# A change to a kernel

A Trainium2 kernel in raw Bass. Each change is traced through the code before it is run; then its result is given, and at the end why.

## The inputs

From the reference program:

~~~python
D_MODEL = 1024
BATCH = 1
SEQ = 256
DEPTH = 2
N_A_LAYERS = DEPTH // 2
N_B_LAYERS = DEPTH - N_A_LAYERS
RMS_EPS = 1e-6
GATED_NORM_EPS = 1e-5
SSM_EXPAND = 2
SSM_D_INNER = SSM_EXPAND * D_MODEL
SSM_HEAD_DIM = 64
SSM_N_HEADS = SSM_D_INNER // SSM_HEAD_DIM
SSM_N_GROUPS = 8
SSM_D_STATE = 128
SSM_CONV = 4
SSM_CHUNK = 128
SSM_CONV_DIM = SSM_D_INNER + 2 * SSM_N_GROUPS * SSM_D_STATE
SSM_IN_DIM = SSM_D_INNER + SSM_CONV_DIM + SSM_N_HEADS
ATT_PATTERNS = ((128, 1), (512, 4), (2048, 16))
ATT_N_GROUPS = len(ATT_PATTERNS)
ATT_HEAD_DIM = 128
ATT_HEADS_PER_GROUP = 8
ATT_KV_HEADS_PER_GROUP = 2
ATT_Q_DIM = ATT_N_GROUPS * ATT_HEADS_PER_GROUP * ATT_HEAD_DIM
ATT_KV_DIM = ATT_N_GROUPS * ATT_KV_HEADS_PER_GROUP * ATT_HEAD_DIM
ATT_OUT_DIM = ATT_HEADS_PER_GROUP * ATT_HEAD_DIM
ROPE_DIM = ATT_HEAD_DIM // 4
ROPE_THETA = 500000.0
FFN_DIM = 2816
FFN_CONV = 3
CHUNK = 64
RET_HEADS = 4
RET_QK_DIM = 256
RET_V_DIM = 512
RET_QK_W = RET_HEADS * RET_QK_DIM
def setup_inputs(seed=0):
    out = dict(first_inputs(seed))
    for name, value in second_inputs(seed + 1).items():
        if name != "x":
            out[name + "_2"] = value
    return out
def setup_inputs(seed=0):
    import zlib
    import numpy as np
    out = dict(_drawn_inputs(seed))
    spreads = {}
    factors = {'ssm_conv_b': 2.733,
     'ssm_d': 5.885,
     'ssm_norm': 3.941,
     'kv_norm': 8.0,
     'b_norm': 8.0,
     'ffn_norm': 3.376,
     'b_gate_2': 8.0,
     'ret_gn_g_2': 6.129,
     'conv_ln_g_2': 5.001,
     'conv_ln_b_2': 5.593,
     'b_conv_out_2': 3.33,
     'norm_xattn_g_2': 8.0,
     'norm_mem_g_2': 8.0,
     'norm_ffn_g_2': 2.776,
     'ffn_dw_b_2': 4.089,
     'norm_final_g_2': 2.842}
    for name, (base, spread) in spreads.items():
        noise = np.random.default_rng([zlib.crc32(name.encode()), seed]).standard_normal(out[name].shape)
        drawn = base * np.exp(spread * noise) if base else spread * noise
        out[name] = __import__('jax').numpy.asarray(drawn.astype(out[name].dtype))
    for name, factor in factors.items():
        out[name] = (out[name] * factor).astype(out[name].dtype)
    return out
~~~

## The kernel

This version passes the check below. Parts that the changes do not touch are left out, as marked.

~~~python
from contextlib import ExitStack, contextmanager
import numpy as np
import concourse.bass as bass
import concourse.mybir as mybir
F32 = mybir.dt.float32
F32R = mybir.dt.float32r
I32 = mybir.dt.int32
ACT = mybir.ActivationFunctionType
ALU = mybir.AluOpType
AX_X = mybir.AxisListType.X
P = 128
T = 256
TT = T // P
D = 1024
DC = D // P
SSM_IN = 2048
SSM_C = SSM_IN // P
HEADS_S, HEAD_S = 32, 64
# ... lines 19 to 26 left out
ROPE = 32
# ... lines 28 to 33 left out
NORM_PIECES = 4
# ... lines 35 to 43 left out
CONV_AT, MIX_AT, MEM_AT, XN_AT, HEADS_AT, RET_AT, MIXER_AT, LATE_AT = 0, DC, 22, 0, DC, 6, 22, 22
# ... lines 45 to 47 left out
def segments():
    s = [("xbc", "feat", DC, 16, 0), ("z", "feat", DC, 8, 0), ("ssm_out", "deep", SSM_C, 8, DC)]
    s += [("up_a", "feat", DC, FC, 0), ("down", "pair", FC // 2, 16, DC)]
    s += [("att_k", "feat", DC, 3, 0), ("att_v", "tok", DC, 3, DC), ("att_q", "feat", DC, 12, 2 * DC)]
    s += [("att_o", "feat", DC, 4, 0)]
    s += [("up_a", "feat", DC, FC, 0), ("down", "pair", FC // 2, 16, DC)]
    for _ in range(LAYERS2):
        s += [("glu", "feat", DC, 8, MIXER_AT), ("ret_q", "feat", DC, 4, MIXER_AT), ("ret_k", "feat", DC, 4, MIXER_AT),
              ("ret_v", "tok_pair", DC // 2, 8, MIXER_AT), ("ret_g", "feat", DC, 8, MIXER_AT),
              ("gates", "feat", DC, 8, MIXER_AT), ("ret_out", "deep", 16, 8, RET_AT), ("mem_k", "feat", DC, 4, MEM_AT), ("conv_out", "feat", DC, 4, CONV_AT),
# ... lines 58 to 61 left out
class Seg:
    def __init__(self, name, kind, nk, units, chunk0, base, at):
        self.name, self.kind, self.nk, self.units, self.chunk0 = name, kind, nk, units, chunk0
        self.base, self.at = base, at
        self.size = NARROW if kind == "pair" else WIDE
def plan():
    segs, base, rows = [], 0, {WIDE: 0, NARROW: 0}
    for name, kind, nk, units, chunk0 in segments():
        s = Seg(name, kind, nk, units, chunk0, base, 0)
# ... lines 71 to 78 left out
        n, first = 0, s.base + s.peel
# ... lines 80 to 100 left out
class Engine:
# ... lines 102 to 110 left out
    def passed(self, sem, n):
        self.seen[sem] = self.seen.get(sem, 0) + n
# ... lines 113 to 119 left out
        before = dict(self.seen)
# ... lines 121 to 128 left out
    def sweep(self, seg, body, steps=None):
        for u in range(seg.peel):
            body(u, u)
        first = seg.peel
# ... lines 133 to 139 left out
def build(nc, dram):
# ... lines 141 to 143 left out
    elsewhere = (base_of("att_o")[0] + 2,)
    col, ncol = column_names()
    with ExitStack() as ctx:
# ... lines 147 to 158 left out
        in_hi, in_lo = in_both[:, :, 0], in_both[:, :, 1]
# ... lines 160 to 170 left out
        ARENA = 14400
# ... lines 172 to 182 left out
        xn = view(ARENA - 2048, DC, T)
# ... lines 184 to 263 left out
        inh_ready = sem("inh_ready")
        in_ready = sem("in_ready")
# ... lines 266 to 342 left out
        def walk():
# ... lines 344 to 349 left out
            take.next = lambda: left[0]
            return take
        n = NORM_PIECES
        pieces = [("norm", n), ("groups", GROUPS_S), ("norm", n), ("hid", FC)]
        pieces += [("norms", 2 * n), ("heads", ATT_H), ("norm", n), ("hid", FC)]
        pieces += LAYERS2 * [("norm", n), ("ret", 8), ("memory", n), ("conv", 2), ("mix", 4), ("xheads", XH),
                             ("norm", n), ("hid", FC)]
        piece, made, count = {}, {}, {"all": 0, "vector": 0, "pool": 0}
        for name, n in pieces:
            maker = "pool" if name in ("groups", "hid", "ret", "mix") else "vector"
            piece.setdefault(name, []).append(count["all"])
# ... lines 361 to 375 left out
        def unit_bank(seg, j):
            return acc[(seg.base + j) % (2 if seg.name == "att_q" else 4)]
        def slots(first, n):
            at = first % IN_CHUNKS
            return slice(at, at + n)
# ... lines 381 to 389 left out
        def stages(*first_stack, second):
            for stage in first_stack:
                stage()
            for l in range(LAYERS2):
                for stage in second(l):
                    stage()
# ... lines 396 to 402 left out
        def _(sp):
# ... lines 404 to 421 left out
            def rows(g):
# ... lines 423 to 430 left out
                for half in range(2):
                    sp.dma_start(e_off[g % 3][half * HEAD_S:(half + 1) * HEAD_S].rearrange("p (c l) -> p c l", c=2),
                                 src[1:2].rearrange("a (c k l) -> a k c l", c=2, k=2)[:, half].broadcast_to([HEAD_S, 2, P])
# ... lines 434 to 455 left out
            for s in segs:
# ... lines 457 to 460 left out
                if s.name == "up_a" and layer == 0 and s.base < 50:
# ... lines 462 to 471 left out
        def _(pe):
# ... lines 473 to 475 left out
            def parts(name, nth, n, each, low, per=1, first=0):
                high, made_low = piece[name][nth] + first, made[name][nth] + first
                return [(range(each * p, each * (p + 1)), high + per * (p + 1), low, made_low + per * (p + 1)) for p in range(n)]
            def units(name, second_half=None, after=None, needs=None, bank=None, within=None, early=None, early_at=0, stats=None, wide_tail=False):
# ... lines 480 to 484 left out
                def body(u, j):
# ... lines 486 to 498 left out
                    elif seg.name in ("up_a", "up_b") and j >= TWO_FROM:
# ... lines 500 to 503 left out
                    if seg.name == "att_q" and j >= 2:
# ... lines 505 to 507 left out
                    def product(m, k, w, moving, start=False, stop=False):
                        first = early_at if early is not None and j < EARLY else seg.chunk0
# ... lines 510 to 516 left out
                    if seg.name in ("up_a", "up_b") and TWO_FROM <= j < TWO_TO:
                        banks = two_banks(seg, j)
                        def both_inputs(m, ks):
                            for k in ks:
                                ins = mm(banks[m][:], hi[:, k, m * P:(m + 1) * P], in_both[:, seg.chunk0 + k].rearrange("p a l -> p (a l)"),
# ... lines 522 to 525 left out
                        for m in range(2):
                            for k in range(nk):
                                mm(banks[m][:, 0:T], lo[:, k, m * P:(m + 1) * P], in_hi[:, seg.chunk0 + k, :], start=False, stop=False)
                        for m in range(2):
                            last = both_inputs(m, range(1, nk))
                    elif side_by_side(seg.name, j, seg.units):
                        begins, ends = not (pair and j % 2), not pair or j % 2 == 1
                        def both_parts(ks):
                            for k in ks:
                                first = seg.chunk0 - (22 if seg.name == "ssm_out" and k >= 14 else 0)
# ... lines 536 to 543 left out
                        for k in range(nk):
                            if pair and j % 2 and k == nk - 3:
                                pe.wait_ge(gin_ready, second_half)
                            last = product(0, k, lo, in_hi)
                        if ends:
                            last = both_parts(range(1 if begins else 0, nk))
                    elif early == -1 and j == 0:
                        for m in range(tiles):
                            for k in range(nk):
# ... lines 553 to 561 left out
                                product(m, k, hi, in_hi, start=k == 0)
                            for k in range(nk):
                                if m == 0:
                                    pe.wait_ge(early_lo, k + 1)
                                product(m, k, hi, in_lo)
                            for k in range(nk):
# ... lines 568 to 571 left out
                                last = product(m, k, lo, in_hi, stop=k == nk - 1)
                    elif early is not None and j < EARLY:
                        for m in range(tiles):
                            for k in range(nk):
                                if j == 0 and m == 0:
                                    pe.wait_ge(early_hi, DC * (early + 1) + k + 1)
                                product(m, k, hi, in_hi, start=k == 0)
                                product(m, k, lo, in_hi)
                            for k in range(nk):
                                if j == 0 and m == 0:
                                    pe.wait_ge(early_lo, DC * (early + 1) + k + 1)
                                last = product(m, k, hi, in_lo, stop=k == nk - 1)
# ... lines 584 to 588 left out
                            if j == EARLY - 1 and m == 0 and early == -1:
                                pe.wait_ge(ssm_in, 16 * 3)
                                pe.wait_ge(val_ready, NORM_PIECES)
                                dt_products(0)
                    elif needs and j == (0 if early is None else EARLY):
                        for m in range(tiles):
                            for chunks, high, _, _ in needs:
                                if m == 0:
                                    pe.wait_ge(inh_ready, high)
                                for k in chunks:
                                    product(m, k, hi, in_hi, start=k == 0)
                                    product(m, k, lo, in_hi)
                            for chunks, _, low_sem, low in needs:
                                if m == 0:
                                    pe.wait_ge(low_sem, low)
                                for k in chunks:
                                    last = product(m, k, hi, in_lo, stop=k == nk - 1)
                    else:
                        for m in range(tiles):
                            for k in range(nk):
                                if pair and j % 2 and k == nk - 3:
                                    pe.wait_ge(gin_ready, second_half)
                                product(m, k, hi, in_hi, start=k == 0 and not (halves and j % 2))
                                product(m, k, hi, in_lo)
                                last = product(m, k, lo, in_hi, stop=k == nk - 1 and not (halves and j % 2 == 0))
# ... lines 614 to 618 left out
                def groups(u, pieces):
# ... lines 620 to 625 left out
                    for ready, signal in ((0, 1), (2, 3)):
                        for piece_of in pieces:
                            pe.wait_ge(inh_ready if ready == 0 else piece_of[2], piece_of[signal])
                            for k in piece_of[0]:
                                c = seg.chunk0 + k - (22 if k >= 14 else 0)
                                out = acc[g % 4][:, 0:T]
                                if ready == 0:
                                    mm(out, hi[:, k, :], in_hi[:, c, :], start=k == 0, stop=False)
                                    mm(out, lo[:, k, :], in_hi[:, c, :], start=False, stop=False)
                                else:
                                    last = mm(out, hi[:, k, :], in_lo[:, c, :], start=False, stop=k == nk - 1)
# ... lines 637 to 639 left out
            def some_chunks(seg, u, ks, back, high, low, low_sem=in_ready):
# ... lines 641 to 646 left out
                pe.wait_ge(inh_ready, high)
                pe.wait_ge(low_sem, low)
                for m in range(2):
                    out, at = acc[g % 4][:, m * T:(m + 1) * T], slice(m * P, (m + 1) * P)
                    for k in ks:
                        c = seg.chunk0 + k
                        mm(out, hi[:, k, at], in_hi[:, c, :], start=k == 0 and m == 0, stop=False)
                        mm(out, hi[:, k, at], in_lo[:, c, :], start=False, stop=False)
                        last = mm(out, lo[:, k, at], in_hi[:, c, :], start=False, stop=k == DC - 1 and m == 1)
# ... lines 656 to 684 left out
            def ssd_second(g):
# ... lines 686 to 690 left out
                for t in range(TT):
                    for h in range(4):
                        c, half = h // 2, h % 2 * HEAD_S
                        last = mm(pC[half:half + HEAD_S, (2 * c + t) * P:(2 * c + t + 1) * P], xdt[:, t, h, :],
# ... lines 695 to 719 left out
            def dt_products(t):
                for k in range(DC):
                    last = mm(pB[:, t * HEADS_S:(t + 1) * HEADS_S], xn[:, k, t * P:(t + 1) * P], w_dt[:, k, :],
# ... lines 723 to 727 left out
            def mamba():
# ... lines 729 to 762 left out
                E.passed(in_ready, NORM_PIECES)
                project("xbc", after=first_half, needs=parts("norm", 0, NORM_PIECES, DC // NORM_PIECES, in_ready),
                        early=-1, early_at=DC)
                E.passed(silu_ready, 16)
                project("z", after=second_half, within=within_second)
                early_groups = parts("groups", 0, 4, 2, gin_ready)
                late_groups = parts("groups", 0, GROUPS_S, 2, gin_ready)[4:7] + [
                    (range(14, 16), piece["groups"][0] + GROUPS_S, group_low, 1)]
# ... lines 771 to 778 left out
                E.passed(gin_ready, GROUPS_S - 1)
                E.passed(y_ready, GROUPS_S)
# ... lines 781 to 784 left out
            def ffn(name, nth, early):
                def run():
                    E.passed(in_ready, NORM_PIECES)
                    project(name, needs=parts("norm", nth, NORM_PIECES, DC // NORM_PIECES, in_ready),
                            early=early, early_at=LATE_AT, stats=norm_stats, wide_tail=early > 0)
                    E.wait(gin_ready, FC // 2)
                    E.passed(gin_ready, FC // 2)
                    project("down", E.seen[gin_ready], after=memory_stats if early == 0 else None)
                return run
# ... lines 794 to 808 left out
            def att_turn(h):
                pe.wait_ge(pn_v, 2 * h + 2)
                if h:
                    pe.wait_ge(pt_a, 3 * h)
                    if h >= 2 or h % 2 == 0:
                        pe.wait_ge(in_ready, made["heads"][0] + (h if h == 7 else h - h % 2))
# ... lines 815 to 820 left out
            def att_out(h, beside):
                pe.wait_ge(pt_a, 3 * h + (4 if beside else 3))
                if h:
                    pe.wait_ge(in_ready, made["heads"][0] + h)
# ... lines 825 to 831 left out
            def attention():
                E.passed(in_ready, NORM_PIECES)
                project("att_k", early=1, stats=norm_stats)
                project("att_v", needs=parts("norms", 0, NORM_PIECES, DC // NORM_PIECES, in_ready))
                E.passed(in_ready, NORM_PIECES)
                def heads(u, j):
                    if j in turns_at:
                        att_turn(turns_at[j])
                    if j in scores_at:
                        att_scores(scores_at[j])
                    if j in outs_at:
                        att_out(outs_at[j], j in turns_at)
                project("att_q", after=heads, needs=parts("norms", 0, NORM_PIECES, DC // NORM_PIECES, in_ready, first=NORM_PIECES))
                seg, unit, _ = units("att_o")
                def some(u, ks):
                    some_chunks(seg, u, ks, 1, piece["heads"][0] + ks[-1] + 1, made["heads"][0] + ks[-1] + 1)
                some(0, (0, 1))
                att_scores(6)
                att_out(5, False)
                some(0, (2, 3))
                att_scores(7)
                some(0, (4,))
                att_turn(6)
                some(0, (5,))
                some(1, (0, 1))
                att_out(6, False)
                some(1, (2,))
                att_turn(7)
                some(1, (3,))
                some(0, (6,))
                att_out(7, False)
                some(1, (4, 5))
                some(0, (7,))
                some(1, (6, 7))
                E.passed(in_ready, ATT_H)
                for u in range(2, seg.units):
                    unit(u, u)
# ... lines 869 to 895 left out
            def mixer(l):
                def run():
                    E.passed(in_ready, NORM_PIECES)
                    project("glu", needs=parts("norm", 3 + 2 * l, NORM_PIECES, DC // NORM_PIECES, in_ready),
# ... lines 900 to 927 left out
                    E.wait(in_ready, NORM_PIECES)
                    project("mem_k")
                    E.wait(in_ready, 2)
                    project("conv_out")
                    E.passed(gin_ready, 4)
                    seg, unit, _ = units("mix")
                    def some(u, ks):
                        n = ks[-1] // 2 + 1
                        some_chunks(seg, u, ks, 3, piece["mix"][l] + n, made["mix"][l] + n, gin_ready)
# ... lines 937 to 961 left out
            def x_out(l, h):
# ... lines 963 to 966 left out
                if h >= 2:
                    pe.wait_ge(in_ready, made["xheads"][l] + h - 1)
# ... lines 969 to 974 left out
            def cross(l):
                def run():
# ... lines 977 to 992 left out
                    def some(u, ks):
                        some_chunks(seg, u, ks, 3, piece["xheads"][l] + ks[-1] // 2 + 1, made["xheads"][l] + ks[-1] // 2 + 1)
# ... lines 995 to 1001 left out
                    E.passed(in_ready, XH)
# ... lines 1003 to 1005 left out
            ffn_b = lambda l: ffn("up_b", 4 + 2 * l, 5 + 3 * l)
            stages(mamba, ffn("up_a", 1, 0), attention, ffn("up_a", 2, 2), second=lambda l: (mixer(l), cross(l), ffn_b(l)))
# ... lines 1008 to 1017 left out
        def _(dve):
# ... lines 1019 to 1022 left out
            def split(u, seg, j):
# ... lines 1024 to 1028 left out
                tt(w_lo[g % RAW][:, 0:n], raw[g % RAW][:, 0:n], w_hi[g % HI][:, 0:n], ALU.subtract).then_inc(lo_ready, 1)
# ... lines 1030 to 1088 left out
            def residual(name, nth=None, gain=None, at=0, twice=False, beside=None, final=False):
# ... lines 1090 to 1097 left out
                def early_parts(c, n):
                    for m in range(n):
                        ts(in_hi[:, bass.ds(c + (at + m), 1), :], x[:, bass.ds(c + m, 1), :], column(c, m), None, ALU.mult
                           ).then_inc(early_hi, 1)
                    for m in range(n):
                        dve.wait_ge(early_hi, c + (DC * (nth + 1) + m + 1))
                        stt(out=in_lo[:, bass.ds(c + (at + m), 1), :], in0=x[:, bass.ds(c + m, 1), :], scalar=column(c, m),
                            in1=in_hi[:, bass.ds(c + (at + m), 1), :], op0=ALU.mult, op1=ALU.subtract).then_inc(early_lo, 1)
# ... lines 1106 to 1176 left out
                E.passed(sum_ready, 1 + DC)
# ... lines 1178 to 1180 left out
            def residual_pairs(name, nth, gain, at):
# ... lines 1182 to 1185 left out
                    dve.wait_ge(unit_done, seg.base + u + 1)
                    bank = acc[(seg.base + u) % 4]
                    for m in range(2):
                        c = x[:, 2 * u + m, :]
                        ins = tt(c, bank[:, m * T:(m + 1) * T], c, ALU.add)
                        E.mark(ins) if m == 0 else ins.then_inc(acc_free, 1)
                def low(u):
                    for c in (2 * u, 2 * u + 1):
                        dve.wait_ge(early_hi, DC * (nth + 1) + c + 1)
                        stt(out=in_lo[:, at + c, :], in0=x[:, c, :], scalar=wcol(gain, c), in1=in_hi[:, at + c, :],
                            op0=ALU.mult, op1=ALU.subtract).then_inc(early_lo, 1)
                def sums_of(u):
                    E.wait(square_a)
                    for m in range(2):
                        dve.wait_ge(sum_ready, 2 * u + (sums + 1 + m))
                        tt(ssum, ssum, sq2[:, m, :], ALU.add).then_inc(sum_ready, 1)
                if seg.base + 2 not in elsewhere:
                    split(2, seg, 2)
                add(0)
                add(1)
                split(3, seg, 3)
                low(0)
                low(1)
                sums_of(0)
                sums_of(1)
                split(4, seg, 4)
                add(2)
                low(2)
                sums_of(2)
                add(3)
                dve.wait_ge(acc_free, seg.base + 4)
                for c in (6, 7):
                    ts(in_hi[:, at + c, :], x[:, c, :], wcol(gain, c), None, ALU.mult).then_inc(early_hi, 1)
                low(3)
                sums_of(3)
                split(5, seg, 5)
                E.passed(sum_ready, 1 + DC)
                dve.wait_ge(acc_free, seg.base + seg.units)
                dve.wait_ge(sum_ready, E.seen[sum_ready])
            def squares(src, c):
                tt(sq[:, c:c + 2, :], src[:, c:c + 2, :], src[:, c:c + 2, :], ALU.mult).then_inc(sq_ready, 1)
            def reciprocal_std(out):
                E.wait(std_ready)
                E.mark(recip(out, std[:]))
                E.settle()
            def scaled(name, src, r, out, signal, chunks=range(DC)):
                for c in chunks:
                    column = two_gain[:, c:c + 1] if name is None else wcol(name, c)
                    ins = stt(out=out[:, c, :], in0=src[:, c, :], scalar=column, in1=r[:], op0=ALU.mult, op1=ALU.mult)
                    if c % (DC // NORM_PIECES) == DC // NORM_PIECES - 1:
                        ins.then_inc(signal, 1)
                    else:
                        E.mark(ins)
            def low_parts(src, chunk0, pieces, each, first=0):
                for n in range(first, pieces):
                    E.wait(inh_ready)
                    cs_ = slots(chunk0 + n * each, each)
# ... lines 1243 to 1257 stand in the diff
                banks = banks_of(u)
                for late in range(1, SSM_TAPS):
                    for m in range(2):
                        w = wcol("ssm_conv_w", chunks[m] * SSM_TAPS + SSM_TAPS - 1 - late)
                        if late > 1:
                            E.settle(1)
                        o = cv[u % 3][:, m, late:T]
                        ins = stt(out=o, in0=banks[m][:, 0:T - late], scalar=w, in1=o, op0=ALU.mult, op1=ALU.add)
                        E.mark(ins) if late < SSM_TAPS - 1 or m == 0 else ins.then_inc(acc_free, 1)
            def dt_first():
                dve.wait_ge(ssm_in, 16 * 3)
                dve.wait_ge(dt_mm, 1)
                tt(dt_raw, pB[:, 0:64].rearrange("p (t h) -> p t h", t=TT), dtb.unsqueeze(1).broadcast_to([P, TT, HEADS_S]),
                   ALU.add).then_inc(dt_v, 1)
            def dt_second():
                flat = lambda v: v.rearrange("p t h -> p (t h)")
                dve.wait_ge(dt_a, 1)
                ts(flat(dt_one), flat(dt_exp), 1.0, None, ALU.add).then_inc(dt_v, 1)
                dve.wait_ge(dt_v, 2)
                E.mark(ts(flat(dt_fix), flat(dt_one), -1.0, None, ALU.add))
                E.settle()
                E.mark(tt(dt_fix, dt_exp, dt_fix, ALU.subtract))
                E.mark(recip(flat(dt), flat(dt_one)))
                E.settle()
                E.mark(tt(dt_fix, dt_fix, dt, ALU.mult))
            def dt_third():
                dve.wait_ge(dt_a, 2)
                E.settle()
                E.mark(stt(out=dt, in0=dt_raw, scalar=0.0, in1=dt_log, op0=ALU.max, op1=ALU.add))
                E.settle()
                E.mark(tt(dt, dt, dt_fix, ALU.add))
                E.settle()
                stt(out=adt, in0=dt, scalar=-1.0, in1=ea.unsqueeze(1).broadcast_to([P, TT, HEADS_S]),
                    op0=ALU.mult, op1=ALU.mult).then_inc(dt_v, 1)
            def ssd_in(g):
                hs = slice(4 * g, 4 * g + 4)
                dve.wait_ge(ssd_tr, g + 1)
                if g:
                    dve.wait_ge(ydiag_mm, g)
                E.mark(tt(xdt, pA[:].rearrange("p (t h d) -> p t h d", t=TT, h=4),
                          dt[:, :, hs].unsqueeze(3).broadcast_to([P, TT, 4, HEAD_S]), ALU.mult))
                E.settle()
                if g == 0:
                    dve.wait_ge(dt_a, 3)
                E.mark(tt(xw, xdt[:, 0], dec_st[:, hs].unsqueeze(2).broadcast_to([P, 4, HEAD_S]), ALU.mult))
            def ssd_product(g):
                dve.wait_ge(dec_a, g + 1)
                dve.wait_ge(copy_a, g + 1)
                cb = pB[:, P:3 * P].rearrange("p (t l) -> p t l", t=TT)
                tt(seg_m[g % 2], seg_m[g % 2], cb.unsqueeze(2).broadcast_to([P, TT, 4, P]), ALU.mult).then_inc(m_v, 1)
            def ssd_inner(g):
                dve.wait_ge(ydiag_mm, g + 1)
                for c in range(2):
                    y = xbc[:, 2 * g + c, :]
                    E.mark(stt(out=y, in0=y, scalar=wcol("ssm_d", 2 * g + c), in1=pC[:, c * T:(c + 1) * T],
                               op0=ALU.mult, op1=ALU.add))
# ... lines 1314 to 1342 left out
            def mamba():
                nc.vector.memset(ones[:], 1.0).then_inc(ones_in, 1)
                dve.wait_ge(cols_in, 16)
                def first_split(half):
                    at = slice(half * WIDE // 2, (half + 1) * WIDE // 2)
                    if half == 0:
# ... lines 1349 to 1351 left out
                    tt(w_lo[0][:, at], raw[0][:, at], w_hi[0][:, at], ALU.subtract).then_inc(lo_ready if half else half_lo, 1)
                for i in range(DC // 2):
                    dve.wait_ge(x_in[i], 16)
                    for c in (2 * i, 2 * i + 1):
                        ts(in_hi[:, DC + c, :], x[:, c, :], wcol("a_norm", c), None, ALU.mult).then_inc(early_hi, 1)
                    for c in (2 * i, 2 * i + 1):
                        dve.wait_ge(early_hi, c + 1)
                        stt(out=in_lo[:, DC + c, :], in0=x[:, c, :], scalar=wcol("a_norm", c), in1=in_hi[:, DC + c, :],
                            op0=ALU.mult, op1=ALU.subtract).then_inc(early_lo, 1)
# ... lines 1361 to 1369 left out
                scaled("a_norm", x, rstd, xn, val_ready)
                scale_unit(xbc_seg, -1, 0)
                low_parts(xn, 0, NORM_PIECES // 2, DC // NORM_PIECES)
                scale_unit(xbc_seg, -1, 1)
                low_parts(xn, 0, NORM_PIECES, DC // NORM_PIECES, first=NORM_PIECES // 2)
# ... lines 1375 to 1413 left out
                E.passed(silu_ready, 16 + GROUPS_S)
# ... lines 1415 to 1443 left out
                dve.wait_ge(inh_ready, piece["groups"][0] + GROUPS_S)
                tt(in_lo[:, 0:2, :], xbc[:, 14:16, :], in_hi[:, 0:2, :], ALU.subtract).then_inc(group_low, 1)
                E.passed(inh_ready, GROUPS_S)
# ... lines 1447 to 1457 left out
            def ffn_a(layer):
                def run():
                    nth = 2 * layer
                    norm(f"ffn_norm{layer}", nth)
                    hid0 = made["hid"][layer]
                    conv, seg = f"ffn_conv{layer}", take("up_a")
# ... lines 1464 to 1509 left out
                    E.passed(silu_ready, FC)
                    E.passed(inh_ready, FC)
# ... lines 1512 to 1519 left out
            def ffn_b(l):
                def run():
                    norm(f"f_norm{l}", 5 + 3 * l)
# ... lines 1523 to 1555 left out
                    for u in range(TWO_FROM, TWO_TO):
# ... lines 1557 to 1559 left out
                        E.passed(silu_ready, 1)
# ... lines 1561 to 1566 left out
                    E.passed(inh_ready, FC)
# ... lines 1568 to 1589 left out
            def att_low(h):
                dve.wait_ge(inh_ready, piece["heads"][0] + h + 1)
                tt(in_lo[:, h, :], turn_z[:, 0:T], in_hi[:, h, :], ALU.subtract).then_inc(in_ready, 1)
# ... lines 1593 to 1600 left out
            def attention():
                norm("kv_norm", 1, DC)
                project("att_k", nth=1)
                dve.wait_ge(tab_in, 16)
                def queries(u, j, banks):
                    if j == 0:
                        dve.wait_ge(in_ready, made["norms"][0] + NORM_PIECES)
                        scaled("b_norm", x, rstd, xn, val_ready)
                    if j == 1:
                        low_parts(xn, 2 * DC, NORM_PIECES, DC // NORM_PIECES)
# ... lines 1611 to 1613 left out
                project("att_v", None, queries)
                seg = take("att_q")
# ... lines 1616 to 1641 left out
                split(2, take.next(), 2)
                att_low(6)
                att_low(7)
                E.passed(inh_ready, ATT_H)
                nc.vector.tensor_copy(small[:, 8:9], tables[:, 640:641]).then_inc(tab_free, 1)
                residual_pairs("att_o", 2, "ffn_norm1", LATE_AT)
# ... lines 1648 to 1671 left out
            def rotary(u, j, banks):
# ... lines 1673 to 1681 left out
                E.mark(tt(qk[:, bass.ds(u, 1), o, :], rt[:, 0:1, :], rt[:, 3:4, :], ALU.subtract))
# ... lines 1683 to 1726 left out
            def mixer(l):
                def run():
                    norm(f"mix_norm{l}" if l else None, 3 + 3 * l, MIXER_AT)
# ... lines 1730 to 1770 left out
                    E.passed(inh_ready, 8)
                    def conv_end(u, j, banks):
# ... lines 1773 to 1787 left out
                        if j == 5:
                            low_parts(mem_t, MEM_AT, NORM_PIECES, DC // NORM_PIECES)
# ... lines 1790 to 1795 left out
                    def normed(u, j, banks):
                        if j in (1, 2):
                            low_parts(cvo[:, 4 * j - 4:], CONV_AT + 4 * j - 4, 1, 4)
# ... lines 1799 to 1811 left out
                    E.passed(inh_ready, 4)
# ... lines 1813 to 1831 left out
            def x_low(l, h):
                dve.wait_ge(inh_ready, piece["xheads"][l] + h + 1)
                at = HEADS_AT + 2 * h
                tt(in_lo[:, at:at + 2, :], (pD, pB)[h % 2][:].rearrange("p (c l) -> p c l", c=2), in_hi[:, at:at + 2, :], ALU.subtract
                   ).then_inc(in_ready, 1)
            def cross(l):
                def run():
# ... lines 1839 to 1861 left out
                    E.passed(inh_ready, XH)
# ... lines 1863 to 1872 left out
            stages(mamba, ffn_a(0), attention, ffn_a(1), second=lambda l: (mixer(l), cross(l), ffn_b(l)))
            finish()
        @block.scalar
        def _(act):
# ... lines 1877 to 1925 left out
            def high_parts(src, chunk0, pieces, each, ready=None):
                for n in range(pieces):
                    if ready is not None:
                        E.wait(ready)
                    copy(in_hi[:, slots(chunk0 + n * each, each), :], src[:, n * each:(n + 1) * each, :]
                         ).then_inc(inh_ready, 1)
            def norm(chunk0=0, roots=norm_root):
                seg = take.next()
# ... lines 1934 to 1936 left out
                high_parts(xn, chunk0, NORM_PIECES, DC // NORM_PIECES, val_ready)
# ... lines 1938 to 1942 left out
            def residual(name, nth, gain, at):
                seg = take(name)
                def high(u):
                    act.wait_ge(acc_free, seg.base + u + 1)
                    for c in (2 * u, 2 * u + 1):
                        fn(in_hi[:, at + c, :], x[:, c, :], ACT.Copy, scale=wcol(gain, c)).then_inc(early_hi, 1)
# ... lines 1949 to 2016 left out
            def group_high(g):
                act.wait_ge(scaled_v, g + 1)
                at = DC + 2 * g if g < 7 else 0
                copy(in_hi[:, at:at + 2, :], xbc[:, 2 * g:2 * g + 2, :]).then_inc(inh_ready, 1)
            def mamba():
# ... lines 2022 to 2035 left out
                high_parts(xn, 0, NORM_PIECES, DC // NORM_PIECES, val_ready)
# ... lines 2037 to 2054 left out
                def tap(u):
# ... lines 2056 to 2058 left out
                    if u == 2:
                        act.wait_ge(in_ready, NORM_PIECES)
# ... lines 2061 to 2142 left out
                E.passed(y_ready, GROUPS_S)
                act.wait_ge(rest_in, 32)
                project("ssm_out")
            def hidden(ready):
                def use(u, j, banks):
# ... lines 2148 to 2151 left out
                    copy(in_hi[:, bass.ds(u + DC, 1), :], f_h[:, r, :].unsqueeze(1)).then_inc(inh_ready, 1)
                return use
            def ffn_a(layer):
                def run():
                    norm()
                    seg, conv = take("up_a"), f"ffn_conv{layer}"
# ... lines 2158 to 2160 left out
                    def high(u):
                        E.wait(hid_ready)
                        copy(in_hi[:, u + DC, :], f_h[:, u % 2, :]).then_inc(inh_ready, 1)
# ... lines 2164 to 2202 left out
            def ffn_b(l):
                def run():
                    norm()
# ... lines 2206 to 2209 left out
                    def high(u):
                        copy(in_hi[:, u + DC, :], f_h[:, u % 2, :]).then_inc(inh_ready, 1)
# ... lines 2212 to 2257 left out
            def att_high(h):
                act.wait_ge(o_mm, h + 1)
                copy(in_hi[:, h, :], turn_z[:, 0:T]).then_inc(inh_ready, 1)
# ... lines 2261 to 2271 left out
            def attention():
                norm(DC)
                project("att_k", lambda u, j, banks: rope_out(u, acc[(segs[5].base + u) % 4], 1.0), nth=1)
                v_copy = copy_out(tokens_of(v_tok))
                def values(u, j, banks):
                    v_copy(u, j, banks)
                    if j == 1:
                        high_parts(xn, 2 * DC, NORM_PIECES, DC // NORM_PIECES, val_ready)
                project("att_v", values, steps={a_order: 1})
                seg = take("att_q")
# ... lines 2282 to 2302 left out
                split(2, take.next(), 2)
# ... lines 2304 to 2318 left out
                residual("att_o", 2, "ffn_norm1", LATE_AT)
# ... lines 2320 to 2366 left out
            def ret_high(l, u):
                act.wait_ge(gated_v, 8 * l + u + 1)
                copy(in_hi[:, 2 * u + RET_AT:2 * u + RET_AT + 2, :], ret_y[:, 2 * u:2 * u + 2, :]).then_inc(inh_ready, 1)
            def mixer(l):
                def run():
                    norm(MIXER_AT, norm_root if l else two_roots)
# ... lines 2373 to 2398 left out
                    def conv_stats(u, j, banks):
# ... lines 2400 to 2402 left out
                        if j == 3:
                            high_parts(mem_t, MEM_AT, NORM_PIECES, DC // NORM_PIECES, val_ready)
# ... lines 2405 to 2412 left out
                    def conv_branch(u, j, banks):
# ... lines 2414 to 2417 left out
                        E.wait(lnn_v, NORM_PIECES // 2)
# ... lines 2419 to 2423 left out
                    def mixed(u, j, banks):
                        E.wait(val_ready)
                        copy(in_hi[:, bass.ds(u * 2 + MIX_AT, 2), :], gate[:, bass.ds(u * 2 + DC, 2), :]).then_inc(inh_ready, 1)
# ... lines 2427 to 2440 left out
                copy(x_pt[:, h], pC[:].rearrange("p (s l) -> p s l", s=TT)).then_inc(xpt_a, 1)
            def x_high(l, h):
                act.wait_ge(xo_mm, XH * l + h + 1)
                at = HEADS_AT + 2 * h
                copy(in_hi[:, at:at + 2, :], (pD, pB)[h % 2][:].rearrange("p (c l) -> p c l", c=2)).then_inc(inh_ready, 1)
            def cross(l):
                def run():
                    q = take("mem_q")
                    split(2, q, 2)
                    norm_root()
                    split(3, q, 3)
                    for u in range(4):
                        if u >= 2:
                            split(u + 2, q, u + 2)
                        if u >= 2:
                            x_exp(l, u - 2)
                        if u == 3:
                            x_turned(l, 0)
                    v = take("mem_v")
                    v_out = wide_out(v.base, x_v)
                    for u in range(4):
                        if u == 3:
                            act.wait_ge(unit_done, v.base + u + 1)
                            v_out(u, u, None)
                        split(u + 2, v, u + 2)
                        if u == 1:
                            act.wait_ge(unit_done, v.base + u + 1)
                            v_out(u, u, None)
                        if u < 2:
                            x_exp(l, u + 2)
                        if u < 3:
                            x_turned(l, u + 1)
                        if u == 2:
                            x_high(l, 0)
                            x_high(l, 1)
                    x_high(l, 2)
                    x_high(l, 3)
                    residual_tiles("mem_o", 5 + 3 * l)
                return run
            stages(mamba, ffn_a(0), attention, ffn_a(1), second=lambda l: (mixer(l), cross(l), ffn_b(l)))
            root_table()
            E.wait(ssum_ready)
            root(pB[:, 0:2], 1.0 / D, "eps_rms", std_ready, small[:, 0:2])
        @block.gpsimd
        def _(pool):
            E = Engine(pool, p_order)
            take = walk()
            tt, ts, stt = nc.gpsimd.tensor_tensor, nc.gpsimd.tensor_scalar, nc.gpsimd.scalar_tensor_tensor
            def skip(*names):
                for n in names:
                    take(n)
            def low_parts(name, first_piece, dst, src, before=None):
                seg = take(name)
                def body(u, j):
                    if before:
                        before(u, j)
                    pool.wait_ge(inh_ready, u + (first_piece + 1))
# ... lines 2498 to 2503 stand in the diff
                    pool.wait_ge(silu_ready, u + (gates + 1))
                    if TWO_FROM <= u < TWO_TO:
                        pool.wait_ge(val_taps, (TWO_TO - TWO_FROM) * n + u - TWO_FROM + 1)
                    else:
                        pool.wait_ge(acc_free, u + (seg_base + 1))
                    pool.wait_ge(gin_ready, u + (made["hid"][n] - 1))
                    tt(f_h[:, j % 2, :], f_s[:, j % 2, :], f_v[:, j % 2, :], ALU.mult).then_inc(hid_ready, 1)
                def multiply_sum(u, j):
                    if not TWO_FROM <= u < TWO_TO:
                        return
                    pool.wait_ge(silu_ready, 16 + GROUPS_S + n * FC + 8 * (n - 1) + u + 1)
                    pool.wait_ge(acc_free, u + (seg.base + 1))
                    pool.wait_ge(gin_ready, u + (made["hid"][n] - 1))
                    tt(f_h[:, j % 2, :], f_s[:, j % 2, :], f_b[:, j % 2, 0, :], ALU.mult).then_inc(hid_ready, 1)
# ... lines 2518 to 2523 stand in the diff
                seg = None
# ... lines 2525 to 2530 stand in the diff
                    low_parts("conv_out", piece["mix"][l], lambda u: bass.ds(u * 2 + MIX_AT, 2),
                              lambda u, j: gate[:, bass.ds(u * 2 + DC, 2), :])
                    skip("mix")
                return run
            def ssd_mask(g):
                pool.wait_ge(rows_in[g % 2], 32 * (g // 2 + 1))
                seg = seg_m[g % 2].rearrange("p t h l -> p (t h) l")
                tt(seg, seg, tri_mask.unsqueeze(1).broadcast_to([P, TT * 4, P]), ALU.add).then_inc(seg_v, 1)
            def mamba():
                for g in range(GROUPS_S):
                    ssd_mask(g)
                for g in range(GROUPS_S - 1):
                    pool.wait_ge(inh_ready, piece["groups"][0] + g + 1)
                    d = slice(DC + 2 * g, DC + 2 * g + 2)
                    tt(in_lo[:, d, :], xbc[:, 2 * g:2 * g + 2, :], in_hi[:, d, :], ALU.subtract).then_inc(gin_ready, 1)
                skip("xbc", "z", "ssm_out")
            stages(mamba, ffn("up_a", 0), lambda: skip("att_k", "att_v", "att_q", "att_o"),
                   ffn("up_a", 1), second=lambda l: (mixer(l), lambda: skip("mem_q", "mem_v", "mem_o"),
                                                     ffn("up_b", 2 + l)))
def tiles(w, order=None):
    k, n = w.shape
    v = w.reshape(k // P, P, n // P, P)
    if order is not None:
        v = v[:, :, order]
    nk, per = (8, 2) if k == D else ((16, 1) if k == 16 * P else (FC // 2, 1))
    if k == FFN:
        v = v.reshape(2, nk, P, n // P, P).transpose(3, 0, 2, 1, 4)
        return v.reshape(-1, P, nk * P)
    v = v.reshape(nk, P, n // P // per, per, P).transpose(2, 1, 0, 3, 4)
    return v.reshape(-1, P, nk * per * P)
def wide_tiles(w):
    k, n = w.shape
    v = w.reshape(2, k // P // 2, P, n // 512, 512).transpose(3, 0, 2, 1, 4)
    return v.reshape(-1, P, k // P // 2 * 512)
def columns(v):
    return np.asarray(v).reshape(-1, P).T
def constants():
    f = np.float32
    i = np.arange(P)
    tri = (i[:, None] <= i[None, :])
    out = {"ident": np.eye(P, dtype=f), "ones": np.ones((P, P), f)}
    pos = np.arange(T).astype(f)
    half = ROPE // 2
    inv = np.power(f(500000.0), -np.arange(0, ROPE, 2, dtype=f) / f(ROPE)).astype(f)
    ang = (pos[None, :] * inv[:, None]).astype(f)
    t1 = np.zeros((P, 2048), f)
    t1[:, 1792:1920] = tri
    t1[:, 1920:2048] = np.where(tri, f(0), f(NEG))
    t1[0:2 * ROPE, 0:T] = 1
    for first, sign in ((0, f(-1)), (ROPE, f(1))):
        t1[first:first + half, 0:T] = np.cos(ang)
        t1[first:first + half, T:2 * T] = sign * np.sin(ang)
    for t, at in ((0, 640), (1, 1024)):
        w = (t + 1) * P
        rel = (t * P + i)[:, None] - np.arange(w)[None, :]
        for g, (win, dil) in enumerate(zip(ATT_WINDOW, ATT_DILATION)):
            seen = (rel >= 0) & (rel <= win) & (rel % dil == 0)
            t1[:, at + g * w:at + (g + 1) * w] = np.where(seen, f(0), f(NEG))
    out["tables1"] = t1
    dec = np.zeros((P, RH, 384), f)
    for h in range(RH):
        lg = np.log(1.0 - 2.0 ** (-5.0 - h))
        m, n = np.arange(T)[:, None], np.arange(T)[None, :]
        full = np.where(m // RCHUNK == n // RCHUNK, np.exp(lg * np.abs(n - m)),
                        np.where(m // RCHUNK < n // RCHUNK, np.exp(lg * np.maximum(n - m, 0)), 0.0)) * RQK ** -0.5
        dec[:, h, 0:T] = full[0:P]
        dec[:, h, T:384] = full[P:, P:]
    out["decay"] = dec.reshape(P, RH * 384)
    return out
def arrays(v):
    f = np.float32
    v = {k: np.asarray(a) for k, a in v.items()}
    pairs = np.arange(2 * FC).reshape(2, FC).T.reshape(-1)
    wi = v["ssm_w_in"][0]
    q_order = np.arange(ATT_G * ATT_H).reshape(ATT_G, ATT_H // 2, 2).transpose(1, 0, 2).reshape(-1)
    wide, narrow = [], []
# ... lines 2607 to 2610 left out
    half = ROPE // 2
    dims = np.concatenate([np.arange(half), np.arange(ROPE, ROPE + half), np.arange(half, ROPE), np.arange(ROPE + half, HD)])
# ... lines 2613 to 2664 left out
~~~

## The check

Each version is built for the chip and then run in the instruction-level simulator with its race detector on. The run must end, and the outputs must be finite and agree with the reference within bounds. A version can fail by a data race, a semaphore race, a deadlock, NaN or inf, wrong values, a read of memory that it has not written, or a refusal by the build. The simulator fills memory that was never written with NaN and refuses most reads of bytes that still belong to an earlier tile.

## Change 1, to the kernel above

~~~diff
--- before.py
+++ after.py
@@ -1243,15 +1243,14 @@
                     tt(in_lo[:, cs_, :], src[:, n * each:(n + 1) * each, :], in_hi[:, cs_, :], ALU.subtract
                        ).then_inc(in_ready, 1)
             def norm(name, nth, chunk0=0):
-                seg, half = take.next(), NORM_PIECES // 2
+                seg = take.next()
                 split(2, seg, 2)
                 reciprocal_std(rstd[:])
                 scaled(name, x, rstd, xn, val_ready)
                 scale_unit(seg, nth, 0)
-                low_parts(xn, chunk0, half, DC // NORM_PIECES)
                 scale_unit(seg, nth, 1)
                 split(3, seg, 3)
-                low_parts(xn, chunk0, NORM_PIECES, DC // NORM_PIECES, first=half)
+                E.passed(inh_ready, NORM_PIECES)
             def conv4(u):
                 chunks = conv_chunks(u)
                 dve.wait_ge(tap_a, u + 1)
@@ -2498,6 +2497,12 @@
                     d = dst(u)
                     tt(in_lo[:, d, :], src(u, j), in_hi[:, d, :], ALU.subtract).then_inc(gin_ready, 1)
                 E.sweep(seg, body)
+            def norm_low_parts(nth, chunk0):
+                each = DC // NORM_PIECES
+                for n in range(NORM_PIECES):
+                    pool.wait_ge(inh_ready, piece["norm"][nth] + n + 1)
+                    d = slots(chunk0 + n * each, each)
+                    tt(in_lo[:, d, :], xn[:, n * each:(n + 1) * each, :], in_hi[:, d, :], ALU.subtract).then_inc(in_ready, 1)
             def ffn(name, n):
                 def multiply(u, j):
                     seg_base, gates = seg.base, 16 + GROUPS_S + n * FC
@@ -2518,6 +2523,7 @@
                 def run():
                     nonlocal seg
                     seg = take.next()
+                    norm_low_parts(n + 1 if name == "up_a" else 2 * n, 0)
                     low_parts(name, piece["hid"][n], lambda u: bass.ds(u + DC, 1), lambda u, j: f_h[:, j % 2].unsqueeze(1),
                               multiply if name == "up_a" else multiply_sum)
                     skip("down")
@@ -2525,6 +2531,7 @@
                 return run
             def mixer(l):
                 def run():
+                    norm_low_parts(3 + 2 * l, MIXER_AT)
                     skip("glu", "ret_q", "ret_k", "ret_v")
                     low_parts("ret_g", piece["ret"][l], lambda u: bass.ds(u * 2 + RET_AT, 2), lambda u, j: ret_y[:, bass.ds(u * 2, 2), :])
                     skip("gates", "ret_out", "mem_k")
~~~

### Trace

1. The diff, hunk by hunk.
 - Vector `norm`: both `low_parts(xn, chunk0, ...)` calls go, with their `E.wait(inh_ready)`, their writes of `in_lo` and four increments of `in_ready`; `E.passed(inh_ready, NORM_PIECES)` is added and `half` goes.
 - Pool: a new `norm_low_parts(nth, chunk0)` reads `xn` and `in_hi`, writes `in_lo` and increments `in_ready`.
 - Pool `ffn.run`: calls it with `n + 1` for `up_a`, `2 * n` for `up_b`, chunk 0.
 - Pool `mixer.run`: calls it with `3 + 2 * l`, `MIXER_AT`.

2. Legality of the new instruction. `tt` on the Pool block is `nc.gpsimd.tensor_tensor`. `xn` is a view into the arena at `ARENA - 2048`, and the Pool block already writes `in_lo` from `in_hi` with the same subtract in `ssd`'s group loop. Nothing is in PSUM, which the Trainium skill closes to GpSimd. The names `slots`, `piece`, `xn`, `DC` and `NORM_PIECES` are defined in `build` or at module level. Each trip covers 8 // 4 = 2 chunks. Legal as far as the lines show.

3. Are the thresholds right? Counting `pieces` with FC = 22: norm 0 starts at 0, groups at 4, norm 1 at 12, hid at 16, norms at 38 (8 pieces), heads at 46 (8), norm 2 at 54. For `up_a`, n = 0: `piece["norm"][1]` = 12, waits 13, 14, 15, 16, writing slots 0:2, 2:4, 4:6, 6:8. For n = 1: index 2, waits 55 to 58. For `up_b`, n = 2 + l: index 4 + 2l, which equals the tensor engine's `ffn("up_b", 4 + 2 * l, ...)`. The mixer uses 3 + 2l, as does the tensor engine's `parts("norm", 3 + 2 * l, ...)`. All four families match.

4. Is the operand data there? At the first new trip, ACT's `high_parts(xn, chunk0, NORM_PIECES, DC // NORM_PIECES, val_ready)` waits on `val_ready`, which `scaled` raises on its last chunk of each piece, then copies into `in_hi` and increments `inh_ready`. A Pool wait for 13 therefore implies the first `xn` piece and the first `in_hi` piece have been written. The read side is ordered.

5. Does the older content of `in_lo` slots 0:8 still have readers? Slots 0:2 held group 7's low half, read by `ssm_out`. The norm's scale comes from the sums of the residual, which depends on the `ssm_out` products. That chain precedes `val_ready`, hence `inh_ready`, hence the Pool write. Whether any vector or scalar write into the arena overlaps `xn` while the Pool still reads it turns on arena views that are left out; no fault can be read from the printed lines.

6. Can the mixed makers of `in_ready` meet a wrong wait? In mamba the vector engine makes 1 to 4. In ffn 0 the Pool makes 5 to 8, after step 4's chain. `made` counts "norm" under "vector", so `made["norm"][1]` = 4 and the tensor engine waits for 5 to 8. The values agree, and the earlier increments lie far behind the new ones through `inh_ready`. Vector bookkeeping also agrees: four single waits are replaced by one `passed` of 4.

7. Who calls the vector `norm`? The printed calls are `ffn_a` (`ffn_norm{layer}`), `attention` (`norm("kv_norm", 1, DC)`), `mixer` and `ffn_b`. Mamba calls `low_parts` directly. So four kinds of callers lost their low parts, while the Pool gained calls in two functions, `ffn` and `mixer`, which cover three kinds. Which Pool code stands for attention? The stage list reads `lambda: skip("att_k", "att_v", "att_q", "att_o")`, and no hunk touches it. `skip` only runs `take(n)`, which advances a walker. The question is whether anything else makes the low parts for `kv_norm` at chunks DC to DC + 7.

8. Following attention with values. After ffn 0, `in_ready` is 8. `made["norms"][0]` is the vector count so far, 4 + 4 = 8. The tensor engine's `project("att_v", needs=parts("norms", 0, NORM_PIECES, DC // NORM_PIECES, in_ready))` takes the `needs` branch at j = 0, since `early` is None there. It waits `inh_ready` 39 to 42, which ACT's `norm(DC)` supplies, and then `in_ready` 9, 10, 11, 12.

9. Candidates for increments 9 to 12. On the vector engine, `queries` at j == 0 executes `dve.wait_ge(in_ready, made["norms"][0] + NORM_PIECES)`, a wait for 12. Its next increments of `in_ready` lie behind that wait: `low_parts(xn, 2 * DC, ...)` at j == 1, then `att_low`. `att_k` itself gets its low chunks through `early_lo`, a different semaphore, so it may finish. Those early parts also do not raise `in_ready`.

10. Could the Pool run ahead and fill the count? After the skip it enters `ffn("up_a", 1)` and calls `norm_low_parts(2, 0)`, whose first wait is `inh_ready` ≥ 55. Attention's high parts must first bring the count from 42 to 54. ACT raises 43 to 46 in `values` at j == 1 after `val_ready` from `scaled("b_norm", ...)`, which stands behind the vector wait for 12. The head pieces come later still. The Pool therefore stays at 42 < 55.

11. The cycle closes. The tensor engine needs `in_ready` 9 to start the low products of `att_v`; the vector engine cannot increment before 12 is reached; ACT waits for the vector engine; the Pool waits for ACT. `in_ready` stays at 8. The stall follows from the program lists alone, so it holds on every schedule. It also precedes any use of the unwritten `kv_norm` low parts, so stale values are not consumed by `att_v`.

12. Weighing. The Pool calls that were added are correctly numbered and their inputs ordered. The remaining doubt is an arena overlap with `xn` in the first feed-forward stage, which would be a possible race but rests on lines left out. The missing low parts of `kv_norm` are certain. The forecast is that the run stops in the attention stage, at `att_v`, with all engines waiting.

Verdict before the run: it deadlocks (chance of passing: 2 in 100).

### Result

The version deadlocked.

~~~text
DeadlockException: Deadlock detected!
simulate(): machine quiescent with 58 timeline(s) still parked — deadlock:
  core 0 I-17916: parked on SemWait { wait: SyncWait { sync_type: semaphore, id: 134, ant_name: Some("in_ready"), wait_mode: sem_ge_imm, wait_value: Some(12), wait_reg: None }, receive_overhead_ns: 7 }
  core 0 I-22540: parked on SemWait { wait: SyncWait { sync_type: semaphore, id: 107, ant_name: Some("unit_done"), wait_mode: sem_ge_imm, wait_value: Some(74), wait_reg: None }, receive_overhead_ns: 8 }
[cut]
~~~

## Trying a fix

Steps 7 to 11 found this fault. The first parked wait, `in_ready` at 12, is the vector wait in `queries`; the other line's `unit_done` at 74 is the first `att_v` unit, whose base is 73. Pool must supply the four missing `kv_norm` increments.

~~~diff
--- before.py
+++ after.py
@@ -2498,8 +2498,8 @@
                     tt(in_lo[:, d, :], src(u, j), in_hi[:, d, :], ALU.subtract).then_inc(gin_ready, 1)
                 E.sweep(seg, body)
-            def norm_low_parts(nth, chunk0):
+            def norm_low_parts(nth, chunk0, name="norm"):
                 each = DC // NORM_PIECES
                 for n in range(NORM_PIECES):
-                    pool.wait_ge(inh_ready, piece["norm"][nth] + n + 1)
+                    pool.wait_ge(inh_ready, piece[name][nth] + n + 1)
                     d = slots(chunk0 + n * each, each)
                     tt(in_lo[:, d, :], xn[:, n * each:(n + 1) * each, :], in_hi[:, d, :], ALU.subtract).then_inc(in_ready, 1)
@@ -2552,5 +2552,5 @@
                     tt(in_lo[:, d, :], xbc[:, 2 * g:2 * g + 2, :], in_hi[:, d, :], ALU.subtract).then_inc(gin_ready, 1)
                 skip("xbc", "z", "ssm_out")
-            stages(mamba, ffn("up_a", 0), lambda: skip("att_k", "att_v", "att_q", "att_o"),
+            stages(mamba, ffn("up_a", 0), lambda: (norm_low_parts(0, DC, "norms"), skip("att_k", "att_v", "att_q", "att_o")),
                    ffn("up_a", 1), second=lambda l: (mixer(l), lambda: skip("mem_q", "mem_v", "mem_o"),
                                                      ffn("up_b", 2 + l)))
~~~

Pool waits for `inh_ready` 39 to 42, writes chunks 8 to 15 and raises `in_ready` from 8 to 12. The vector wait for 12 then also protects `xn` before `b_norm` overwrites it. The later `b_norm` parts stay on the vector engine. The main remaining risk is a left-out arena view that overlaps `xn` while Pool reads it, chiefly beside the early units of a feed-forward stage; a pass is still more likely. Chance of passing: 77 in 100.

The patched version passed the check.

The run confirms that Pool's four increments let attention finish with correct values and no reported race; it was not run on a chip. The patch cures the fault and keeps the low parts on Pool, with no added wait elsewhere. "Pool must supply" is too strong: low parts kept on the vector engine for `kv_norm` would also supply them, but give up part of the change. The overlap doubt rested on left-out arena views.

## Why change 1 failed

The rule comes from the code: a wait needs enough increments that do not depend on it. Before the change, the vector `norm` made the low parts for each of its callers, and those of `kv_norm` came ahead of the wait in `queries`. The change removed them there, and Pool's attention stage only ran `skip`, so no engine could raise `in_ready` from 8 to 12 without first getting past that wait. A chip would hang too; the Trainium skill lists unsatisfiable semaphore waits among the causes of hangs.

The trace in hindsight. The forecast was right, for the real cause. Steps 7 to 10 decided it.

Step 2 is false in "`ssd`'s group loop": the quoted kind of subtract stands in the Pool's `mamba`. Step 11 is likely false in "ACT waits for the vector engine": ScalarE is likely parked earlier, on the tensor engine's first `att_v` unit.

Step 8's branch choice rests partly on left-out lines, such as `side_by_side`. Step 5's arena overlap also rests on left-out views. The patched version keeps those Pool reads of `xn`, and its simulator run reported no race.

To carry over. When work moves out of a shared helper to another engine, list every caller of the helper and check that the new engine makes each caller's data and semaphore counts, including stages where that engine only skips.
